# A change to a kernel

A Trainium2 kernel in raw Bass. Each change is traced through the code before it is run; then its result is given, and at the end why.

## The inputs

From the reference program:

~~~python
D_MODEL = 1024
BATCH = 1
SEQ = 1024
DEPTH = 1
HEAD_DIM = 64
N_HEADS = 4
BRANCH_W = N_HEADS * HEAD_DIM
N_BRANCH = 4
Q_BLOCK = 128
CMP_BLOCK = 32
SEL_BLOCK = 64
SEL_TOPK = 16
NSA_WINDOW = 512
SWA_WINDOW = 128
SWA_KV_HEADS = 2
RET_CHUNK = 128
RMS_EPS = 1e-6
LN_EPS = 1e-5
NEG_INF = -1e30
TINY = 1e-30
FORCED_SCORE = 1e4
IN_WIDTHS = (
    BRANCH_W, 6 * HEAD_DIM, 3 * N_HEADS, BRANCH_W,
    BRANCH_W, SWA_KV_HEADS * HEAD_DIM, SWA_KV_HEADS * HEAD_DIM, BRANCH_W,
    BRANCH_W, BRANCH_W, BRANCH_W, BRANCH_W,
    BRANCH_W, BRANCH_W, BRANCH_W, BRANCH_W,
)
IN_W = sum(IN_WIDTHS)
IN_OFFSETS = tuple(int(v) for v in np.cumsum(IN_WIDTHS)[:-1])
DEPTH_2 = 2
N_EVEN = (DEPTH_2 + 1) // 2
N_ODD = DEPTH_2 // 2
W_A = D_MODEL
CONV_K = 31
A_GROUPS = 8
H_B = 4
DQK_B = D_MODEL // (2 * H_B)
DV_B = D_MODEL // H_B
W_B = H_B * DV_B
CHUNK = 64
H_C = 8
QK_NOPE = 128
QK_ROPE = 64
V_HEAD = 128
Q_LORA = 3 * D_MODEL // 8
KV_LORA = D_MODEL // 4
W_C = H_C * V_HEAD
def setup_inputs(seed=0):
    out = dict(first_inputs(seed))
    for name, value in second_inputs(seed + 1).items():
        if name != "x":
            out[name + "_2"] = value
    return out
def setup_inputs(seed=0):
    import zlib
    import numpy as np
    out = dict(_drawn_inputs(seed))
    spreads = {}
    factors = {'cmp_pos': 6.573, 'sink': 8.0, 'even_gn_b_2': 4.138, 'odd_g_q_2': 8.0, 'odd_g_kv_2': 6.972}
    for name, (base, spread) in spreads.items():
        noise = np.random.default_rng([zlib.crc32(name.encode()), seed]).standard_normal(out[name].shape)
        drawn = base * np.exp(spread * noise) if base else spread * noise
        out[name] = jnp.asarray(drawn.astype(out[name].dtype))
    for name, factor in factors.items():
        out[name] = (out[name] * factor).astype(out[name].dtype)
    return out
~~~

## The kernel

This version passes the check below. Parts that the changes do not touch are left out, as marked.

~~~python
from contextlib import ExitStack
import numpy as np
import concourse.bass as bass
from concourse import mybir
P = 128
D = 1024
S = 1024
NT = S // P
HALF = 512
BLK = 8
HD = 64
NEG = -1e30
# ... lines 13 to 19 left out
ROPE = 64
# ... lines 21 to 40 left out
CONST = ["ident", "ones_d", "ones_c", "ones_h", "ones", "sum_neg", "neg", "mask_lt", "neg_ge",
         "cum_f", "cum_b", "neg_f", "neg_b", "rot", "ones_q", "ones_kv"]
CI = {n: i for i, n in enumerate(CONST)}
def build(nc, io, out, debug=None):
    ctx = ExitStack()
    with ctx:
# ... lines 47 to 60 left out
        ident = sb("ident", 120.5, [P, P])
# ... lines 62 to 74 left out
        ps = [nc.alloc_psum_tensor(f"ps{i}", [P, 2 * HALF], F32) for i in range(4)]
# ... lines 76 to 86 left out
        dve_own = sem("dve_own")
# ... lines 88 to 127 left out
        def link(eng, which, ins):
            c = own[which]
            eng.wait_ge(c.s, c.inc(ins))
# ... lines 131 to 133 left out
        def end_phase(eng, which):
            ended[which] += 1
            eng.drain().then_inc(phase_end, 1)
            eng.wait_ge(phase_end, 3 * ended[which])
# ... lines 138 to 154 left out
        def pe_gemm(pe, name, n, kt, hi, lo, k0=0, after=None):
# ... lines 156 to 160 left out
            def chunk(j, par):
                s = (n0 + par) % 2
                pe.wait_ge(w_split, n0 + 1 + j)
                for o in range(per):
# ... lines 165 to 168 left out
                    for k in range(kt):
                        b = (o * kt + k) * P
                        if after is not None and o == 0:
                            pe.wait_ge(after.lo_done, after.at['lo_done'] + k + 1)
# ... lines 173 to 186 left out
        def copy_half(eng, which, n, dst):
            def one(j, t):
                if which == "act":
                    eng.activation(dst[:, j, 0:HALF], t[:, 0:HALF], ACT.Copy).then_inc(evac_act, 1)
                else:
                    eng.tensor_copy(dst[:, j, HALF:S], t[:, HALF:S]).then_inc(evac_dve, 1)
# ... lines 193 to 203 left out
        class Norm:
            def __init__(self, name, src, n, ones, gcol, eps=RMS_EPS, shift=None, hi=None, lo=None, into=None,
# ... lines 206 to 209 left out
                self.added, self.squared, self.summed, self.rooted, self.scaled, self.hi_done, self.lo_done = (
                    shared(f"norm_{x}") for x in ("added", "squared", "summed", "rooted", "scaled", "hi", "lo"))
                split = n if hi is not None else 0
                self.at = since("norm", added=n + 2, squared=n, summed=1, rooted=1, scaled=split, hi_done=split,
                                lo_done=split)
            def start(self, v):
                v.memset(self.rt[:], 0.0).then_inc(self.added, 2)
            def square(self, act, k, par):
                act.wait_ge(self.added, self.at['added'] + 1 + k)
                act.activation(self.sq[:, par], self.src[:, k], ACT.Square).then_inc(self.squared, 1)
            def add(self, v, k, par):
                v.wait_ge(self.squared, self.at['squared'] + 1 + k)
                v.wait_ge(self.added, self.at['added'] + 2 + k)
                v.tensor_tensor(self.rt[:], self.rt[:], self.sq[:, par], ALU.add).then_inc(self.added, 1)
            def pe(self, pe):
                pe.wait_ge(self.added, self.at['added'] + self.n + 2)
# ... lines 226 to 229 left out
            def root(self, act):
                act.wait_ge(self.summed, self.at['summed'] + 1)
                act.activation(self.rt[:], ps[2][:], ACT.Sqrt, bias=eps_col(self.eps)).then_inc(self.rooted, 1)
            def invert(self, v):
                v.wait_ge(self.rooted, self.at['rooted'] + 1)
                link(v, "dve", v.reciprocal(self.rs[:], self.rt[:]))
            def split_act(self, act):
                for k in range(self.n):
                    act.wait_ge(self.scaled, self.at['scaled'] + k + 1)
# ... lines 239 to 241 left out
                    act.activation(self.hi[:, k], t, ACT.Copy).then_inc(self.hi_done, 1)
            def scale(self, v, k):
                dst = self.into[:, k] if self.hi is None else self.t[:, k % 2]
                return v.scalar_tensor_tensor(out=dst, in0=self.src[:, k], scalar=self.gcol[:, k:k + 1],
                                              in1=self.rs[:], op0=ALU.mult, op1=ALU.mult)
            def split_dve(self, v):
                def low(k):
                    v.wait_ge(self.hi_done, self.at['hi_done'] + k + 1)
                    v.tensor_tensor(self.lo[:, k], self.t[:, k % 2], self.hi[:, k].bitcast(F32),
                                    ALU.subtract).then_inc(self.lo_done, 1)
                for k in range(self.n):
                    if k >= 2:
                        low(k - 2)
                        v.wait_ge(self.lo_done, self.at['lo_done'] + k - 1)
# ... lines 256 to 271 left out
        class Chain:
            def __init__(self, first, second, keep_to, back=None):
                self.first, self.second, self.keep_to, self.back = first, second, keep_to, back
                self.ready = shared("chain_ready")
                self.at = since("chain", ready=NT)["ready"]
# ... lines 277 to 280 left out
            def act(self, act):
                self.first.root(act)
                for k in range(NT):
                    act.wait_ge(self.ready, self.at + k + 1)
# ... lines 285 to 322 left out
        class Split:
            def __init__(self, name, src, n, hi, lo):
                self.src, self.n, self.hi, self.lo = src, n, hi, lo
                self.hi_done, self.lo_done = shared("split_hi"), shared("split_lo")
                self.at = since("split", hi_done=n, lo_done=n)
            def act(self, act):
                for k in range(self.n):
                    act.activation(self.hi[:, k], self.src[:, k], ACT.Copy).then_inc(self.hi_done, 1)
            def dve(self, v):
                for k in range(self.n):
                    v.wait_ge(self.hi_done, self.at['hi_done'] + k + 1)
                    v.tensor_tensor(self.lo[:, k], self.src[:, k], self.hi[:, k].bitcast(F32),
                                    ALU.subtract).then_inc(self.lo_done, 1)
# ... lines 336 to 340 left out
        def load(act, dst, src):
            act.dma_start(dst, src).then_inc(aux, 16)
# ... lines 343 to 352 left out
        def act_mod(act):
# ... lines 354 to 359 left out
            load(act, ident[:], io["consts"][CI["ident"]])
# ... lines 361 to 388 left out
        class Soft:
# ... lines 390 to 394 left out
            def pe(self, pe, b=0, gb=0):
                U = self.units
                def scores(j):
# ... lines 398 to 401 left out
                    for h0 in range(0, u["L"], HALF):
                        h1 = min(u["L"], h0 + HALF)
                        n = len(u["qk"])
                        for x, (q, k) in enumerate(u["qk"]):
# ... lines 406 to 411 left out
                def values(j):
# ... lines 413 to 417 left out
                    for x, vv in enumerate(u["v"]):
# ... lines 419 to 424 left out
                for j, u in enumerate(U):
# ... lines 426 to 430 left out
                    for x in range(len(u["v"])):
                        mm = pe.transpose(ps[2][:, x * P:(x + 1) * P], self.T[:, j % 3, x * P:(x + 1) * P], ident[:])
# ... lines 433 to 436 left out
            def act(self, act, b=0):
# ... lines 438 to 450 left out
                for j, u in enumerate(U):
                    act.wait_ge(self.t_ready, b + j + 1)
                    w = len(u["v"]) * P
                    act.activation(self.PT[:, j % 2, 0:w], ps[2][:, 0:w], ACT.Copy).then_inc(self.pt_done, 1)
                    if j + 2 < len(U):
                        exp(j + 2)
            def dve(self, v, b=0, gb=0):
# ... lines 458 to 484 left out
                for j, u in enumerate(U):
# ... lines 486 to 525 left out
        def act_prepA(act):
# ... lines 527 to 535 left out
            act.activation(v_sel[:], ps[0][:].rearrange("p (t c) -> p t c", c=P)[:, :, HD:P], ACT.Copy)
            act.activation(proj[HD:P, 3], proj[0:HD, 3], ACT.Copy).then_inc(prepA, 1)
            act.wait_ge(prepA, 5)
            act.activation(v_win[:], ps[1][:].rearrange("p (t c) -> p t c", c=P)[:, :, HD:P], ACT.Copy)
            act.activation(proj[HD:P, 4], proj[0:HD, 4], ACT.Copy).then_inc(prepA, 1)
# ... lines 541 to 543 left out
            act.activation(vc[0:32, :], ps[2][0:32, 0:P], ACT.Copy)
            act.activation(kc2[0:HD, :], ps[3][0:HD, 0:32], ACT.Copy)
            act.activation(kc2[HD:P, :], ps[3][0:HD, 0:32], ACT.Copy).then_inc(prepA, 1)
# ... lines 547 to 558 left out
        def pe_prepA(pe):
            pe.wait_ge(prepA, 2)
            for t in range(NT):
                mm = pe.transpose(ps[0][:, t * P:(t + 1) * P], proj[:, 3, t * P:(t + 1) * P], ident[:])
            mm.then_inc(prepA, 1)
            pe.wait_ge(prepA, 4)
            for t in range(NT):
                mm = pe.transpose(ps[1][:, t * P:(t + 1) * P], proj[:, 4, t * P:(t + 1) * P], ident[:])
# ... lines 567 to 573 left out
            for t in range(NT):
                pe.transpose(ps[0][:, t * P:(t + 1) * P], gT[:, t * P:(t + 1) * P], ident[:])
# ... lines 576 to 614 left out
        def act_prepB(act):
# ... lines 616 to 619 left out
            act.activation(v_swa[:], ps[0][:].rearrange("p (t c) -> p t c", c=P), ACT.Copy)
            act.activation(proj[0:HD, 3], proj[HD:P, 2], ACT.Copy)
            link(act, "act", act.activation(proj[HD:P, 3], proj[HD:P, 2], ACT.Copy))
            act.activation(proj[HD:P, 2], proj[0:HD, 2], ACT.Copy)
            for z in (4, 5):
                act.activation(T3[:, z - 4], proj[:, z], ACT.Sigmoid)
        def pe_prepB(pe):
            for t in range(NT):
                mm = pe.transpose(ps[0][:, t * P:(t + 1) * P], proj[:, 3, t * P:(t + 1) * P], ident[:])
# ... lines 629 to 658 left out
        def act_prep_v(act, sm, zdst):
            for x in range(2):
                act.wait_ge(sm, x + 1)
                act.activation(v_nat[:, :, x * P:(x + 1) * P], ps[x][:].rearrange("p (t c) -> p t c", c=P), ACT.Copy)
# ... lines 663 to 666 left out
        def pe_prep_v(pe, sm):
            for x in range(2):
                for t in range(NT):
                    mm = pe.transpose(ps[x][:, t * P:(t + 1) * P], proj[:, 4 + x, t * P:(t + 1) * P], ident[:])
                mm.then_inc(sm, 1)
        def act_prepC(act):
            for dst, name in ((sum_neg, "sum_neg"), (negs, "neg"), (mask_lt, "mask_lt"), (neg_ge, "neg_ge")):
                load(act, dst[:], io["consts"][CI[name]])
# ... lines 675 to 679 left out
        def pe_stick(pe):
# ... lines 681 to 689 left out
            def sums(j):
# ... lines 691 to 693 left out
                for d in range(it + 1):
                    if d == 0:
                        pe.matmul(t[:, 0:P], ident[:], neg_ge[:], start=False, stop=False, skip_group_check=True)
# ... lines 697 to 827 left out
        def dve_ret(v):
            for j, (p, it, hh) in enumerate(units4):
# ... lines 830 to 848 left out
        def act_ret(act):
            for g in range(2 * NT):
                p, it, _ = units4[2 * g]
                act.wait_ge(ret_o, 2 * g + 2)
                act.activation(o_ret[:, p, it * P:(it + 1) * P], ps[3][:, g % 2 * HALF:g % 2 * HALF + P],
                               ACT.Copy).then_inc(ret_out, 1)
# ... lines 855 to 895 left out
        def act_out1(act):
            def one(j, t):
                act.activation(t[:, 0:2], t[:, 0:2], ACT.Copy)
            for k in range(NT):
                act.wait_ge(merged.lo_done, merged.at["lo_done"] + k + 1)
# ... lines 901 to 919 left out
        G_EPOST, G_OPRE, G_OPOST, G_GNG, G_GNB, G_CB, G_HN, G_Q, G_KV, G_BG, G_INV, G_ALT = (
# ... lines 921 to 963 left out
        def pe_gates(pe):
            pe.wait_ge(gp, 1)
            for t in range(NT):
                mm = pe.transpose(ps[0][:, t * P:(t + 1) * P], gT2[:, 0, t * P:(t + 1) * P], ident[:])
# ... lines 968 to 975 left out
            for d in range(2):
                for t in range(NT):
                    mm = pe.transpose(ps[2 + d][0:4, t * P:(t + 1) * P], a_col[:, d, t], ident[:])
            mm.then_inc(gp, 1)
            pe.wait_ge(gp, 9)
            for d in range(2):
                for t in range(NT):
                    x = (d * NT + t) * 4
                    mm = pe.transpose(ps[0][:, x:x + 4], Mrow[0:4, d, t * P:(t + 1) * P], ident[0:4, 0:4])
# ... lines 985 to 1023 left out
        class Lstm:
            def __init__(self, h):
# ... lines 1026 to 1029 left out
                self.at = since("lstm", bcast=1, turned=2, vn=2, diag=1, s=NT, p=NT, o=NT, o_out=NT, t=1, hn=1, f=2)
# ... lines 1031 to 1036 left out
            def act_w(self, act):
                h = self.h
                act.wait_ge(self.diag, self.at['diag'] + 1)
# ... lines 1040 to 1049 left out
            def dve_w(self, v):
                h = self.h
                v.wait_ge(self.bcast, self.at['bcast'] + 1)
# ... lines 1053 to 1059 left out
            def pe(self, pe):
                def sc(it):
                    if it >= 2:
                        pe.wait_ge(self.p, self.at['p'] + it - 1)
# ... lines 1064 to 1067 left out
                for x in range(2):
                    for t in range(NT):
                        mm = pe.transpose(ps[2 + x][:, t * P:(t + 1) * P], QKV[:, 2 + x, t * P:(t + 1) * P], ident[:])
                    mm.then_inc(self.turned, 1)
                sc(0)
                for it in range(NT):
                    if it + 1 < NT:
                        sc(it + 1)
                    pe.wait_ge(self.p, self.at['p'] + it + 1)
                    if it == 0:
                        pe.wait_ge(self.vn, self.at['vn'] + 2)
                    if it >= 2:
                        pe.wait_ge(self.o_out, self.at['o_out'] + it - 1)
# ... lines 1081 to 1087 left out
            def dve(self, v):
                h = self.h
                def probs(it):
                    v.wait_ge(self.s, self.at['s'] + it + 1)
                    if it >= 2:
                        v.wait_ge(self.o, self.at['o'] + it - 1)
# ... lines 1094 to 1103 left out
                def outs(it):
                    v.wait_ge(self.o, self.at['o'] + it + 1)
# ... lines 1106 to 1123 left out
                v.wait_ge(self.t, self.at['t'] + 1)
                link(v, "dve", v.reciprocal(rr8, ss8))
                v.tensor_tensor(hn, hn, rr8.unsqueeze(2).to_broadcast([P, NT, 256]), ALU.mult).then_inc(self.hn, 1)
            def act(self, act):
                for x in range(2):
                    act.wait_ge(self.turned, self.at['turned'] + x + 1)
                    act.activation(Vn[:, :, x * P:(x + 1) * P], ps[2 + x][:].rearrange("p (t c) -> p t c", c=P),
                                   ACT.Copy).then_inc(self.vn, 1)
                for it in range(NT):
                    act.wait_ge(self.o_out, self.at['o_out'] + it + 1)
                    link(act, "act", act.activation(lsq, hn[:, it], ACT.Square, accum_out=ss8[:, it:it + 1]))
                act.activation(ss8, ss8, ACT.Sqrt, bias=eps_col(RMS_EPS), scale=1.0 / 256).then_inc(self.t, 1)
            def pe_f(self, pe):
                n0 = CHUNK0[f"lstm{self.h}"] + 4
                pe_gemm(pe, n0, 2, 8, H_hi, H_lo)
                pe.wait_ge(self.hn, self.at['hn'] + 1)
                for x in range(2):
                    for t in range(NT):
                        mm = pe.transpose(ps[2 + x][:, t * P:(t + 1) * P], hn[:, t, x * P:(x + 1) * P], ident[:])
# ... lines 1143 to 1148 left out
            def dve_f(self, v):
                h, g0 = self.h, tiles["dve"]
                v.sem_inc(evac_dve, 2)
                for x in range(2):
                    v.wait_ge(evac_act, g0 + 3 + x)
                    v.wait_ge(self.f, self.at['f'] + x + 1)
# ... lines 1155 to 1187 left out
        def act_conv(act):
# ... lines 1189 to 1202 left out
            for c in range(NT + 1):
                b = 7 * (c - 1)
                if c < NT:
                    if c:
                        act.wait_ge(conv_tap, c)
                    for j in range(PE_TAPS):
                        k = CONV_K - PE_TAPS + j
                        ins = act.activation(diag[:, j], ident[:], ACT.Copy, scale=conv_w[:, c, k:k + 1])
# ... lines 1211 to 1229 left out
        def pe_conv(pe):
# ... lines 1231 to 1243 left out
            def mean(c, src, x, at):
                pe.wait_ge(gn_s, 7 * c + at)
# ... lines 1246 to 1311 left out
                link(v, "dve", ins)
                v.wait_ge(conv_tap, c + 1)
                v.tensor_tensor(acc[:], acc[:], ps[2][:], ALU.add).then_inc(gn_s, 1)
            for step in (centre, scale, leave):
                step(NT - 1)
            tiles["dve"] += 24
        split_a = Split("split_a", ya, NT, Z_hi, Z_lo)
        norm_ep = Norm("norm_ep", ACC, NT, ones_d, cols2[:, G_EPOST:G_EPOST + 8], into=ACC)
        norm_o = Norm("norm_o", ACC, NT, ones_d, cols2[:, G_OPRE:G_OPRE + 8], hi=H_hi, lo=H_lo)
        chain_o = Chain(norm_ep, norm_o, keep2, "x1")
        def dve_add(v, norm):
            def one(j, t):
                v.tensor_tensor(ACC[:, j], ACC[:, j], t[:], ALU.add).then_inc(evac_dve, 1)
                norm.add(v, j, 0 if t is ps[0] else 1)
            norm.start(v)
            each_tile(v, "dve", 8, one)
        def act_back(act, src, name):
            for k in range(NT):
                load(act, xk[:, k], src[k])
            back_at[name] = aux_n[0]
        class Silu:
            def __init__(self, name, x, n, t):
                self.x, self.n, self.t = x, n, t
                self.sig, self.used = sem(f"{name}_sig"), sem(f"{name}_used")
            def act(self, act):
                for k in range(self.n):
                    if k >= 2:
                        act.wait_ge(self.used, k - 1)
                    act.activation(self.t[:, k % 2], self.x[:, k], ACT.Sigmoid).then_inc(self.sig, 1)
            def dve(self, v):
                for k in range(self.n):
                    v.wait_ge(self.sig, k + 1)
                    v.tensor_tensor(self.x[:, k], self.x[:, k], self.t[:, k % 2], ALU.mult).then_inc(self.used, 1)
        L6 = sb("L6", V, [P, 6, S])
        FZ = sb("FZ", V + 53, [P, 8, S])
        o_sq = sb("o_sq", V + 24, [P, 2, S])
        o_t = sb("o_t", V + 32, [P, 2, S])
        o_rs = sb("o_rs", V + 40, [P, S])
        o_rt = sb("o_rt", V + 44, [P, S])
        ones_q = sb("ones_q", V + 48, [P, P])
        ones_kv = sb("ones_kv", V + 48.5, [P, P])
        CQ_hi = sb("CQ_hi", 0, [P, 3, S], F32R)
        CQ_lo = sb("CQ_lo", 12, [P, 3, S], F32R)
        CK_hi = sb("CK_hi", 24, [P, 2, S], F32R)
        CK_lo = sb("CK_lo", 32, [P, 2, S], F32R)
        cos2 = sb("cos2", 40, [P, S])
        sin2 = sb("sin2", 44, [P, S])
        KR_hh = sb("KR_hh", 48, [P, S], F32R)
        KR_lo = sb("KR_lo", V + 37, [P, S], F32R)
        QR_hl = sb("QR_hl", 56, [P, S], F32R)
        QN_hi = sb("QN_hi", 52, [P, S], F32R)
        QN_lo = sb("QN_lo", V + 41, [P, S], F32R)
        KN_hi = sb("KN_hi", 60, [P, S], F32R)
        KN_lo = sb("KN_lo", V + 45, [P, S], F32R)
        rp_i = sb("rp_i", V + 24, [P, S], I32)
        rp_a = sb("rp_a", V + 28, [P, S])
        rp_k = sb("rp_k", V + 32, [P, S])
        rp_r = sb("rp_r", V + 36, [P, S])
        rot = sb("rot", V + 52, [P, P])
        VT = sb("VT", V, [P, S])
        VN = sb("VN", V + 4, [P, NT, P])
        mT3 = sb("mT3", V + 8, [P, 3, S])
        QR = mT3[:, 2]
        mPT = sb("mPT", V + 20, [P, 2, S])
        rt1 = sb("rt1", V + 28, [P, S])
        rt2 = sb("rt2", V + 32, [P, S])
        mst = sb("mst", V + 36, [P, 3, 8])
        silu_c = Silu("silu_c", ACC, 8, o_sq)
        norm_q = Norm("norm_q", L6, 3, ones_q, cols2[:, G_Q:G_Q + 3], hi=CQ_hi, lo=CQ_lo, sq=o_sq, t=o_t, rs=o_rs, rt=o_rt)
        norm_kv = Norm("norm_kv", L6[:, 3:5], 2, ones_kv, cols2[:, G_KV:G_KV + 2], hi=CK_hi, lo=CK_lo, sq=o_sq, t=o_t,
                       rs=o_rs, rt=o_rt)
        norm_op = Norm("norm_op", ACC, NT, ones_d, cols2[:, G_OPOST:G_OPOST + 8], into=ACC)
        chain_out = Chain(norm_op, None, out, "x2")
        rope = sem("rope")
        TWO_PI_1, TWO_PI_2 = 6.28125, 1014.0 / 2 ** 19
        TWO_PI_3 = 2 * np.pi - TWO_PI_1 - TWO_PI_2
        ROUND = 1.5 * 2 ** 23
        PI = 3.1415925
        def act_rope(act):
            load(act, rp_i[:], io["positions_2"].to_broadcast([P, S]))
# ... lines 1392 to 1400 stand in the diff
            link(v, "dve", v.tensor_scalar(rp_a[:], rp_k[:], cols2[:, G_INV:G_INV + 1], None, ALU.mult))
            for x in range(2):
                if x:
                    v.wait_ge(rope, 3)
                link(v, "dve", v.tensor_scalar(rp_k[:], rp_a[:], 1 / (2 * np.pi), 0.25 * x, ALU.mult, ALU.add))
                link(v, "dve", v.tensor_scalar(rp_k[:], rp_k[:], ROUND, None, ALU.add))
                link(v, "dve", v.tensor_scalar(rp_k[:], rp_k[:], ROUND, None, ALU.subtract))
                link(v, "dve", v.scalar_tensor_tensor(out=rp_r[:], in0=rp_k[:], scalar=-TWO_PI_1, in1=rp_a[:],
                                                      op0=ALU.mult, op1=ALU.add))
                for c in (TWO_PI_2, TWO_PI_3):
                    link(v, "dve", v.scalar_tensor_tensor(out=rp_r[:], in0=rp_k[:], scalar=-c, in1=rp_r[:],
                                                          op0=ALU.mult, op1=ALU.add))
# ... lines 1413 to 1431 stand in the diff
                         qk=[(q[:, it * P:(it + 1) * P], k) for q, k in (
                             (QN_hi, KN_hi), (QN_hi, KN_lo), (QN_lo, KN_hi),
                             (QR_hl, KR_hh), (QR_hl[0:ROPE], KR_lo[0:ROPE]))],
                         v=[VN[:, t] for t in range(NT)], it=it,
                         o=lambda g: ps[3][:, g % 2 * HALF:g % 2 * HALF + P]) for it in range(NT)]
        mla_head = [None]
        def mla_fin(v, g, u):
            z = ACC[:, mla_head[0], u["it"] * P:(u["it"] + 1) * P]
            return v.tensor_tensor(z, ps[3][:, g % 2 * HALF:g % 2 * HALF + P], z, ALU.mult)
        softM = Soft("mla", unitsM(None), mT3, mPT, mst, mla_fin)
        m_pre, m_vn, m_qr, m_rot, m_rope, m_qh = (
            sem(x) for x in ("m_pre", "m_vn", "m_qr", "m_rot", "m_rope", "m_qh"))
        def pe_mla(pe):
            n0, g0 = CHUNK0["mla"], tiles["pe"]
            with pe.Fori(0, H_C) as i:
                for o, (ch, b0, kt, hi, lo) in enumerate(((0, 0, 3, CQ_hi, CQ_lo), (0, 3, 3, CQ_hi, CQ_lo),
                                                          (0, 6, 2, CK_hi, CK_lo), (1, 0, 2, CK_hi, CK_lo))):
                    s = (n0 + ch) % 2
                    if b0 == 0:
                        pe.wait_ge(w_split, 2 * i + (n0 + ch + 1))
                    pe.wait_ge(evac_act, 4 * i + (g0 + o + 1))
                    pe.wait_ge(evac_dve, 4 * i + (g0 + o + 1))
                    if o == 2:
                        for h in range(2):
                            mm = pe.matmul(ps[2][:, h * HALF:(h + 1) * HALF], rot[:],
                                           QR[:, h * HALF:(h + 1) * HALF], start=True, stop=True)
                        mm.then_inc(m_rot, 1)
                    for k in range(kt):
                        b = (b0 + k) * P
                        for h in range(2):
                            mm = mm3(pe, ps[(g0 + o) % 2][:, h * HALF:(h + 1) * HALF], w_hi[s][:, b:b + P],
                                     w_lo[s][:, b:b + P], hi[:, k, h * HALF:(h + 1) * HALF],
                                     lo[:, k, h * HALF:(h + 1) * HALF], k == 0, k == kt - 1,
                                     opens=b0 == 0 and k == 0 and h == 0)
                    mm.then_inc(out_ready, 1)
                pe.wait_ge(evac_act, 4 * i + (g0 + 6))
                pe.wait_ge(evac_dve, 4 * i + (g0 + 6))
                for t in range(NT):
                    mm = pe.transpose(ps[3][:, t * P:(t + 1) * P], VT[:, t * P:(t + 1) * P], ident[:])
                mm.then_inc(m_pre, 1)
                pe.wait_ge(m_vn, i + 1)
                pe.wait_ge(m_qr, i + 1)
                softM.pe(pe, 8 * i, 8 * i)
                pe.wait_ge(softM.o_out, 8 * i + 8)
            tiles["pe"] += 4 * H_C
        def act_mla(act):
            g0 = tiles["act"]
            r = slice(0, ROPE)
            with act.Fori(0, H_C) as i:
                for o, (dst, w) in enumerate(((QR, HALF), (QN_hi, S), (KN_hi, S), (VT, HALF))):
                    if o == 3:
                        act.wait_ge(m_rope, i + 1)
                        act.activation(QR_hl[r], rt1[r], ACT.Copy).then_inc(m_qh, 1)
                    act.wait_ge(out_ready, 4 * i + (g0 + o + 1))
                    act.activation(dst[:, 0:w], ps[(g0 + o) % 2][:, 0:w], ACT.Copy).then_inc(evac_act, 1)
                act.wait_ge(m_pre, i + 1)
                act.activation(VN[:], ps[3][:].rearrange("p (t c) -> p t c", c=P), ACT.Copy).then_inc(m_vn, 1)
                softM.act(act, 8 * i)
            tiles["act"] += 4 * H_C
        def dve_mla(v):
            g0 = tiles["dve"]
            c = own["dve"]
            r = slice(0, ROPE)
            def half(i, o, dst):
                v.wait_ge(out_ready, 4 * i + (g0 + o + 1))
                v.tensor_copy(dst[:, HALF:S], ps[(g0 + o) % 2][:, HALF:S]).then_inc(evac_dve, 1)
            def low(i, o, hi, lo):
                v.wait_ge(evac_act, 4 * i + (g0 + o + 3))
                v.tensor_tensor(lo[:], ps[(g0 + o) % 2][:], hi[:].bitcast(F32), ALU.subtract).then_inc(evac_dve, 1)
            with v.Fori(0, H_C) as i:
                c.enter(i, 17)
                mla_head[0] = i
                half(i, 0, QR)
                low(i, 1, QN_hi, QN_lo)
                v.wait_ge(m_rot, i + 1)
                v.tensor_tensor(rt1[r], QR[r], cos2[r], ALU.mult)
                link(v, "dve", v.tensor_tensor(rt2[r], ps[2][r], sin2[r], ALU.mult))
                v.tensor_tensor(rt1[r], rt1[r], rt2[r], ALU.add).then_inc(m_rope, 1)
                low(i, 2, KN_hi, KN_lo)
                v.wait_ge(m_qh, i + 1)
                v.tensor_tensor(QR_hl[ROPE:P], rt1[r], QR_hl[r].bitcast(F32), ALU.subtract).then_inc(m_qr, 1)
# ... lines 1513 to 1537 left out
        def act_fft1(act):
            for t in range(NT):
                act.wait_ge(fu, t + 1)
                act.activation(uv(UV_hi, t), ps[t % 2][:].rearrange("p (g x c) -> p x g c", g=4, x=2),
                               ACT.Copy).then_inc(fu_hi, 1)
# ... lines 1543 to 1582 left out
                v.wait_ge(ft_hi, g + 1)
                v.tensor_tensor(FT_lo[:, g], FT[:, g], FT_hi[:, g].bitcast(F32), ALU.subtract)
        def act_dft(act):
            act.wait_ge(ft_lo, 5)
            for g in range(4):
                act.activation(FT_hi[:, g], FT[:, g], ACT.Copy).then_inc(ft_hi, 1)
        def dve_fd(v):
            def one(j, t):
                v.tensor_tensor(FZ[:, 4 + j], FZ[:, 4 + j], t[:], ALU.mult).then_inc(evac_dve, 1)
            each_tile(v, "dve", 4, one)
        split_d = Split("split_d", FZ[:, 4:8], 4, YD_hi, YD_lo)
        stop = (debug or {}).get("stop", "")
        done = sem("out_stored")
        def dump(act):
            n = 0
            for name, t in (debug or {}).get("dump", lambda l: [])(locs).items():
                act.dma_start(debug["outs"][name], t).then_inc(done, 16)
                n += 16
            act.wait_ge(done, n)
        locs = dict(locals())
        @block.tensor
        def _(pe):
            pe.sem_inc(slot_free, 1)
            norm1.pe(pe)
            pe_mod(pe)
            for b in "ABCD":
                pe_gemm(pe, "proj" + b, PROJ[b], 8, H_hi, H_lo, after=norm1 if b == "A" else None)
                end_phase(pe, "pe")
                if b == "A":
                    pe_prepA(pe)
                    end_phase(pe, "pe")
                    softA.pe(pe)
                elif b == "B":
                    pe_prepB(pe)
                    end_phase(pe, "pe")
                    softB.pe(pe)
                elif b == "C":
                    pe_prep_v(pe, prepC)
                    end_phase(pe, "pe")
                    pe_stick(pe)
                else:
                    pe_prep_v(pe, prepD)
                    end_phase(pe, "pe")
                    pe_ret(pe)
                end_phase(pe, "pe")
                pe_gemm(pe, "br" + b, 2, 2, Ya_hi, Ya_lo, after=ysplit[b])
                end_phase(pe, "pe")
                pe_gemm(pe, "merge" + b, 8, 8, H_hi, H_lo)
                end_phase(pe, "pe")
                if stop == b:
                    return
            pe_gemm(pe, "out1", 8, 8, Y_hi, Y_lo, after=merged)
            chain_e.pe(pe)
            if stop == "block1":
                return
            pe_gemm(pe, "gates", 1, 8, H_hi, H_lo, after=norm_e)
            end_phase(pe, "pe")
            pe_gates(pe)
            end_phase(pe, "pe")
            for l in lstm:
                l.pe_w(pe)
                pe_gemm(pe, CHUNK0[f"lstm{l.h}"], 4, 8, H_hi, H_lo)
                end_phase(pe, "pe")
                l.pe(pe)
                l.pe_f(pe)
                end_phase(pe, "pe")
            if stop == "lstm":
                return
            pe_gemm(pe, "out_b", 8, 8, Y_hi, Y_lo, after=split_b)
            end_phase(pe, "pe")
            pe_conv(pe)
            end_phase(pe, "pe")
            pe_gemm(pe, "out_a", 8, 8, Z_hi, Z_lo, after=split_a)
            chain_o.pe(pe)
            if stop == "even":
                return
            pe_gemm(pe, "zc", 8, 8, H_hi, H_lo, after=norm_o)
            end_phase(pe, "pe")
            pe_gemm(pe, "lat", 6, 8, H_hi, H_lo)
# ... lines 1662 to 1672 stand in the diff
            pe_gemm(pe, "out_c", 8, 8, Z_hi, Z_lo, after=split_c)
            end_phase(pe, "pe")
            pe_fft1(pe)
            end_phase(pe, "pe")
            pe_dft(pe)
            end_phase(pe, "pe")
            pe_gemm(pe, "fd", 2, 4, FT_hi, FT_lo)
            end_phase(pe, "pe")
            pe_gemm(pe, "out_d", 4, 4, YD_hi, YD_lo, after=split_d)
            chain_out.pe(pe)
        @block.scalar
        def _(act):
            act.sem_inc(evac_act, 2)
            act_mod(act)
            norm1.act(act)
            for b in "ABCD":
                copy_half(act, "act", PROJ[b], proj)
                end_phase(act, "act")
                if b == "A":
                    act_prepA(act)
                    end_phase(act, "act")
                    softA.act(act)
                elif b == "B":
                    act_prepB(act)
                    end_phase(act, "act")
                    softB.act(act)
                elif b == "C":
                    act_prepC(act)
                    end_phase(act, "act")
                    act_stick(act)
                else:
                    act_prepD(act)
                    end_phase(act, "act")
                    act_ret(act)
                end_phase(act, "act")
                ysplit[b].act(act)
                copy_half(act, "act", 8, R)
                end_phase(act, "act")
                act_merge(act)
                end_phase(act, "act")
                if stop == b:
                    dump(act)
                    return
            merged.act(act)
            act_out1(act)
            chain_e.act(act)
            if stop == "block1":
                dump(act)
                return
            copy_half(act, "act", 1, gT2)
            end_phase(act, "act")
            act_gates(act)
            end_phase(act, "act")
            for l in lstm:
                l.act_w(act)
                copy_half(act, "act", 4, QKV)
                end_phase(act, "act")
                l.act(act)
                l.act_f(act)
                end_phase(act, "act")
            split_b.act(act)
            if stop == "lstm":
                dump(act)
                return
            copy_half(act, "act", 8, ACC)
            load(act, conv_w[:], io["conv_w"])
            load(act, ones_c[:], io["consts"][CI["ones_c"]])
            act.wait_ge(aux, aux_n[0])
            end_phase(act, "act")
            act_conv(act)
            end_phase(act, "act")
            split_a.act(act)
            act.wait_ge(split_a.lo_done, split_a.at["lo_done"] + NT)
            act_back(act, keep1, "x1")
            act_squares(act, norm_ep)
            chain_o.act(act)
            act.wait_ge(kept, kept_n[0])
            if stop == "even":
                dump(act)
                return
            copy_half(act, "act", 8, ACC)
            end_phase(act, "act")
# ... lines 1755 to 1770 stand in the diff
            split_c.act(act)
            copy_half(act, "act", 8, ACC)
            load(act, dft_c[:], io["dft_c"])
            act.wait_ge(aux, aux_n[0])
            end_phase(act, "act")
            act_fft1(act)
            silu_d.act(act)
            end_phase(act, "act")
            act_dft(act)
            end_phase(act, "act")
            act_gemm_none(act, 4)
            end_phase(act, "act")
            split_d.act(act)
            act.wait_ge(split_d.lo_done, split_d.at["lo_done"] + 4)
            act_back(act, keep2, "x2")
            act_squares(act, norm_op)
            chain_out.act(act)
            act.wait_ge(kept, kept_n[0])
        @block.vector
        def _(v):
            v.sem_inc(evac_dve, 2)
            dve_mod(v)
            norm1.invert(v)
            norm1.split_dve(v)
            for b in "ABCD":
                copy_half(v, "dve", PROJ[b], proj)
                end_phase(v, "dve")
                if b == "A":
                    dve_prepA(v)
                    end_phase(v, "dve")
                    dve_silu(v, 5)
                    v.drain()
                    softA.dve(v)
                elif b == "B":
                    end_phase(v, "dve")
                    dve_silu(v, 4)
                    v.drain()
                    softB.dve(v)
                elif b == "C":
                    end_phase(v, "dve")
                    dve_silu_cd(v, PT2)
                    v.drain()
                    dve_stick(v)
                else:
                    end_phase(v, "dve")
                    dve_silu_cd(v, zsig)
                    v.drain()
                    dve_ret(v)
                end_phase(v, "dve")
                ysplit[b].dve(v)
                copy_half(v, "dve", 8, R)
                end_phase(v, "dve")
                dve_merge(v, b == "A")
                end_phase(v, "dve")
                if stop == b:
                    return
            merged.dve(v)
            dve_out1(v)
            chain_e.dve(v)
            if stop == "block1":
                return
            copy_half(v, "dve", 1, gT2)
            end_phase(v, "dve")
            dve_gates(v)
            end_phase(v, "dve")
            for l in lstm:
                l.dve_w(v)
                copy_half(v, "dve", 4, QKV)
                end_phase(v, "dve")
                l.dve(v)
                l.dve_f(v)
                end_phase(v, "dve")
            split_b.dve(v)
            if stop == "lstm":
                return
            copy_half(v, "dve", 8, ACC)
            end_phase(v, "dve")
            dve_conv(v)
            end_phase(v, "dve")
            split_a.dve(v)
            dve_add(v, norm_ep)
            chain_o.dve(v)
            if stop == "even":
                return
            v.wait_ge(kept, 16 * 2 * NT)
            copy_half(v, "dve", 8, ACC)
            end_phase(v, "dve")
# ... lines 1858 to 1870 stand in the diff
            split_c.dve(v)
            copy_half(v, "dve", 8, ACC)
            end_phase(v, "dve")
            dve_fft1(v)
            silu_d.dve(v)
            end_phase(v, "dve")
            dve_dft(v)
            end_phase(v, "dve")
            dve_fd(v)
            end_phase(v, "dve")
            split_d.dve(v)
            v.wait_ge(split_d.lo_done, split_d.at["lo_done"] + 4)
            dve_add(v, norm_op)
            chain_out.dve(v)
def _blocks(w):
    k, n = w.shape
    return w.reshape(k // P, P, n // P, P).transpose(2, 0, 1, 3).reshape(-1, P, P)
def _pad_cols(w, n):
    return np.concatenate([w, np.zeros((w.shape[0], n - w.shape[1]), w.dtype)], axis=1)
def _chunks(blocks):
    b = np.concatenate(blocks, axis=0)
    assert b.shape[0] % BLK == 0
    return b.reshape(-1, BLK, P, P).transpose(0, 2, 1, 3).reshape(-1, P, BLK * P)
def _dft():
    n = np.arange(S)
    a = 2 * np.pi * (np.outer(n, n) % S) / S
    m = np.arange(P)
    b = 2 * np.pi * (np.outer(m, m) % P) / P
    scale = 1.0 / np.sqrt(float(S * P))
    return (np.cos(a).astype(np.float32), np.sin(a).astype(np.float32),
            (np.cos(b) * scale).astype(np.float32), (-np.sin(b) * scale).astype(np.float32))
def _stream(i, dft_cos, dft_sin):
    w_in = i["w_in"][0]
    out = {}
    z = lambda a, b: w_in[:, a:b]
    a_kv = 256
    order = {
        "A": [z(0, 256), z(a_kv, a_kv + 128), z(a_kv + 128, a_kv + 256), z(a_kv + 256, a_kv + 384), z(652, 908),
              _pad_cols(z(640, 652), P)],
        "B": [z(908, 1676)], "C": [z(1676, 2700)], "D": [z(2700, 3724)],
    }
    for n, b in enumerate("ABCD"):
        out["proj" + b] = _blocks(np.concatenate(order[b], axis=1))
        out["br" + b] = _blocks(i["w_br"][0, n])
        out["merge" + b] = _blocks(i["w_merge"][0, n])
    out["out1"] = _blocks(i["w_out"][0])
    we = i["even_w_in_2"][0]
    out["gates"] = _blocks(_pad_cols(we[:, 7168:7184], P))
    for h in range(H_B):
        out[f"lstm{h}"] = _blocks(np.concatenate(
            [we[:, 3072 + 128 * h:3200 + 128 * h], we[:, 3584 + 128 * h:3712 + 128 * h],
             we[:, 4096 + 256 * h:4352 + 256 * h], we[:, 5120 + 256 * h:5376 + 256 * h],
             we[:, 6144 + 256 * h:6400 + 256 * h]], axis=1))
    wo = i["even_w_out_2"][0]
    out["out_b"] = _blocks(wo[1024:])
    out["conv"] = _blocks(np.concatenate(
        [we[:, g + 128 * c:g + 128 * c + 128] for c in range(8) for g in (1024, 0, 2048)], axis=1))
    out["out_a"] = _blocks(wo[:1024])
    wd = i["odd_w_in_2"][0]
    out["zc"] = _blocks(wd[:, 1216:2240])
    out["lat"] = _blocks(np.concatenate([wd[:, 0:640], _pad_cols(wd[:, 640:704], P)], axis=1))
    out["fin"] = _blocks(np.concatenate([wd[:, 704:1216], wd[:, 2240:2752]], axis=1))
    uq, ukv = i["odd_w_uq_2"][0], i["odd_w_ukv_2"][0]
    mla = []
    for h in range(H_C):
        q = uq[:, 192 * h:192 * h + 192]
        kv = ukv[:, 256 * h:256 * h + 256]
        mla += [_blocks(_pad_cols(q[:, 128:], P)), _blocks(q[:, :128]), _blocks(kv[:, :128]), _blocks(kv[:, 128:]),
                np.zeros((6, P, P), np.float32)]
    out["mla"] = np.concatenate(mla)
    wc = i["odd_w_out_2"][0]
    out["out_c"] = _blocks(wc[:1024])
    out["dft"] = np.concatenate([dft_cos[:, :HALF], dft_sin[:, :HALF]], axis=1).reshape(NT, P, BLK, P).transpose(
        0, 2, 1, 3).reshape(-1, P, P)
    out["fd"] = _blocks(i["odd_w_fd_2"][0])
    out["out_d"] = _blocks(wc[1024:])
    for name, n in STREAM:
        assert out[name].shape[0] == n * BLK, (name, out[name].shape, n)
    pad = [np.zeros((BLK * (N_CHUNKS_PADDED - N_CHUNKS), P, P), np.float32)]
    return _chunks([out[name] for name, _ in STREAM] + pad)
def _consts():
    r, c = np.arange(P)[:, None], np.arange(P)[None, :]
    z = np.zeros((P, P))
    rot = z.copy()
    for k in range(32):
        rot[k + 32, k] = -1
        rot[k, k + 32] = 1
    m = {
        "ident": np.eye(P), "ones_d": z + 1.0 / D, "ones_c": z + 1.0 / P, "ones_h": (r // HD == c // HD) / HD,
        "ones": z + 1, "sum_neg": -1.0 * (r >= c), "neg": z - 1, "mask_lt": r < c, "neg_ge": NEG * (r >= c),
        "cum_f": r <= c, "cum_b": r >= c, "neg_f": NEG * (r > c), "neg_b": NEG * (r < c), "rot": rot, "ones_q": z + 1.0 / 384, "ones_kv": z + 1.0 / 256,
# ... lines 1962 to 1994 left out
def layout2(i, cc, cs, col):
    inv = np.float32(10000.0) ** (-np.arange(0, ROPE, 2, dtype=np.float32) / np.float32(ROPE))
# ... lines 1997 to 2022 left out
~~~

## The check

Each version is built for the chip and then run in the instruction-level simulator with its race detector on. The run must end, and the outputs must be finite and agree with the reference within bounds. A version can fail by a data race, a semaphore race, a deadlock, NaN or inf, wrong values, a read of memory that it has not written, or a refusal by the build. The simulator fills memory that was never written with NaN and refuses most reads of bytes that still belong to an earlier tile.

## Change 1, to the kernel above

~~~diff
--- before.py
+++ after.py
@@ -1392,9 +1392,12 @@
             load(act, rot[:], io["consts"][CI["rot"]])
             act.wait_ge(aux, aux_n[0])
             act.drain().then_inc(rope, 1)
-            for x, dst in enumerate((sin2, cos2)):
+            for x, dst in enumerate((o_rs, o_rt)):
                 act.wait_ge(rope, 2 * x + 2)
                 act.activation(dst[:], rp_r[:], ACT.Sin).then_inc(rope, 1)
+        def act_tables(act):
+            act.activation(sin2[:], o_rs[:], ACT.Copy)
+            act.activation(cos2[:], o_rt[:], ACT.Copy).then_inc(rope, 1)
         def dve_rope(v):
             v.wait_ge(rope, 1)
             link(v, "dve", v.tensor_copy(rp_k[:], rp_i[:]))
@@ -1413,19 +1416,22 @@
                 if x:
                     link(v, "dve", v.tensor_scalar(rp_r[:], rp_r[:], np.pi / 2, None, ALU.add))
                 v.tensor_scalar(rp_r[:], rp_r[:], PI, -PI, ALU.min, ALU.max).then_inc(rope, 1)
-            v.wait_ge(rope, 6)
+        def dve_key(v):
+            v.wait_ge(rope, 7)
+            v.wait_ge(norm_kv.lo_done, norm_kv.at["lo_done"] + 2)
             r = slice(0, ROPE)
             v.tensor_tensor(rp_a[r], L6[r, 5], cos2[r], ALU.mult)
-            link(v, "dve", v.tensor_tensor(rp_k[r], ps[2][r], sin2[r], ALU.mult))
+            link(v, "dve", v.tensor_tensor(rp_k[r], ps[3][r], sin2[r], ALU.mult))
             link(v, "dve", v.tensor_tensor(rp_a[r], rp_a[r], rp_k[r], ALU.add))
             v.tensor_copy(KR_hh[ROPE:P], rp_a[r])
             link(v, "dve", v.tensor_copy(KR_hh[r], rp_a[r]))
             v.tensor_tensor(KR_lo[r], rp_a[r], KR_hh[r].bitcast(F32), ALU.subtract)
         def pe_rope(pe):
-            pe.wait_ge(rope, 5)
             for h in range(2):
-                mm = pe.matmul(ps[2][0:ROPE, h * HALF:(h + 1) * HALF], rot[0:ROPE, 0:ROPE],
+                mm = pe.matmul(ps[3][0:ROPE, h * HALF:(h + 1) * HALF], rot[0:ROPE, 0:ROPE],
                                L6[0:ROPE, 5, h * HALF:(h + 1) * HALF], start=True, stop=True)
+            pe.wait_ge(rope, 6)
+            mm = pe.transpose(ps[1][:, 0:P], rot[:], ident[:])
             mm.then_inc(rope, 1)
         def unitsM(dst):
             return [dict(scale=192.0 ** -0.5, first=True, last=True, start=True, stop=True, L=S, rel=None,
@@ -1662,11 +1668,9 @@
             end_phase(pe, "pe")
             pe_gemm(pe, "fin", 8, 8, H_hi, H_lo)
             end_phase(pe, "pe")
+            pe_rope(pe)
             norm_q.pe(pe)
-            end_phase(pe, "pe")
             norm_kv.pe(pe)
-            end_phase(pe, "pe")
-            pe_rope(pe)
             end_phase(pe, "pe")
             pe_mla(pe)
             end_phase(pe, "pe")
@@ -1755,16 +1759,15 @@
             silu_c.act(act)
             copy_half(act, "act", 6, L6)
             end_phase(act, "act")
+            act_rope(act)
             copy_half(act, "act", 8, FZ)
             load(act, ones_q[:], io["consts"][CI["ones_q"]])
             load(act, ones_kv[:], io["consts"][CI["ones_kv"]])
             act.wait_ge(aux, aux_n[0])
             end_phase(act, "act")
+            act_tables(act)
             norm_q.act(act)
-            end_phase(act, "act")
             norm_kv.act(act)
-            end_phase(act, "act")
-            act_rope(act)
             end_phase(act, "act")
             act_mla(act)
             end_phase(act, "act")
@@ -1858,13 +1861,13 @@
             silu_c.dve(v)
             copy_half(v, "dve", 6, L6)
             end_phase(v, "dve")
+            dve_rope(v)
             copy_half(v, "dve", 8, FZ)
             end_phase(v, "dve")
+            v.wait_ge(rope, 6)
             norm_q.dve(v)
-            end_phase(v, "dve")
             norm_kv.dve(v)
-            end_phase(v, "dve")
-            dve_rope(v)
+            dve_key(v)
             end_phase(v, "dve")
             dve_mla(v)
             end_phase(v, "dve")
~~~

### Trace

1. The diff, hunk by hunk.
- `act_rope`: Sin now goes to `o_rs` (V+40..44 KiB) and `o_rt` (V+44..48) instead of `sin2` (44..48) and `cos2` (40..44). New `act_tables` copies them across and increments `rope`.
- `dve_rope` ends early. New `dve_key` waits for `rope` 7 and `norm_kv.lo_done`, and reads `ps[3]` where `ps[2]` stood.
- `pe_rope`: loses its wait for 5, writes `ps[3]`, waits for 6, transposes `rot` into `ps[1][:, 0:P]`, increments `rope`.
- Tensor: `pe_rope` moves before the norms, and two `end_phase` calls go.
- Scalar: `act_rope` moves before the FZ copies, `act_tables` before `norm_q`, and two `end_phase` calls go.
- Vector: `dve_rope` before the FZ copies, `wait_ge(rope, 6)` before `norm_q`, `dve_key` last, and two `end_phase` calls go.

2. Phase counts. Each engine calls `end_phase` after L6, after fin and after the norm and rope work. Each loses exactly two, so `phase_end` targets of `3 * ended[which]` still agree across the three engines.

3. The values of `rope`, by hand. ACT drains: 1. DVE waits 1, and its x=0 clamp gives 2. ACT waits 2, Sin gives 3. DVE at x=1 waits 3 and gives 4. ACT waits 4, gives 5. After the phase end `act_tables` gives 6. PE waits 6, gives 7. DVE waits 6 before `norm_q` and 7 in `dve_key`. Every increment is ordered behind the one before it, so no wait can be met by a different increment. Nothing in 1 to 5 needs PE.

4. Can the fin phase stall? PE runs `pe_gemm "fin"`, whose tiles need ACT and DVE evacuation. Those engines reach the FZ copies only after the rope work, which rests on each other and on DMAs alone. PE merely stands by. The printed lines show no cycle.

5. Memory in the fin phase. fin still reads `H_hi` and `H_lo`, whose addresses are left out. The Sin targets avoid low SBUF and lie at V+40..48. `rp_i`, `rp_a`, `rp_k`, `rp_r` fill V+24..40, L6 ends at V+24, `ones_q` and `ones_kv` take V+48..49, `rot` V+52..52.5, FZ starts at V+53. No two of these overlap. `silu_c` used `o_sq` at V+24..32, but the phase end after L6 precedes the `rp_i` load. The second Sin may still read `rp_r` while DVE copies FZ; different bytes, no trouble.

6. Is `rp_r` overwritten under the first Sin? At x=1 DVE begins with `v.wait_ge(rope, 3)`, which the first Sin raises on completion.

7. `act_tables` reads `o_rs` and `o_rt`, written by the same engine. The phase end puts `eng.drain()` and a wait between, so the data has landed. `sin2` and `cos2` at 40..48 are written after PE has drained fin. CK_lo ends at 40 and KR_hh starts at 48, so neither table is hit by the norm outputs.

8. Suspicion: does `norm_q` clobber `o_rt` before it is copied? `start` does `v.memset(self.rt[:], 0.0)`, and `rt` is `o_rt`. DVE waits for `rope` 6 first, which the second Copy raises. The first Copy, reading `o_rs`, has no increment of its own; the Trainium skill's PSUM page describes ScalarE's queue as strict FIFO, and the first write to `o_rs` is `invert`, which waits for `rooted`. ACT issues that root after several squares that themselves depend on DVE. Ordered.

9. The removed barrier between `norm_q` and `norm_kv`, which share sq, t, rs, rt and `ps[2]`. Call the `added` base B. `norm_q`: start gives B+2, three adds give B+5, PE waits B+5. For `norm_kv` the base is B+5: `square(0)` waits B+6, which only kv's own start (B+7) meets. `square(1)` waits B+7, the same. PE waits B+9. So neither ACT nor PE touches the shared buffers before kv's start, which DVE issues after its `norm_q` work.
- `o_rt`: PE's read ends before `summed`, ACT's root before `rooted`, and DVE's reciprocal is linked. The memset follows all three.
- `ps[2]`: the root read finishes before `rooted`, hence before kv's start and kv's PE sum.
- `o_t`: ACT's Copy reads slot k % 2 and raises `hi_done`; `low(k)` waits for it. The tail of `split_dve` is left out, but `lo_done` is counted as n, so all three lows belong to it. kv's scale comes later.
- `o_sq`: the three adds are DVE work counted in `added` before kv's squares.
The overlap is held by data counters, without the phase barrier.

10. The order of `since` bases: built norm_q, norm_kv, norm_op, and run in that order as before.

11. PE's new start. L6 slot 5 was completed two phases back, `rot` was loaded and `aux` awaited before ACT's phase end. `ps[3]` has no user in the printed norm lines. Output is 64 partitions, 512 columns each in two banks: legal, with `start=True`. The transpose of `rot` takes fp32 [128,128] into `ps[1]` columns 0..127, in one bank. All of `rot` is written, and `ident` is still used later by `pe_mla`. `ps[0]` and `ps[1]` were evacuated before the phase end; nobody reads `ps[1]` now, and `pe_mla` reopens with a start.

12. The increment now sits on the transpose rather than on the matmuls. Does `rope` 7 still cover `ps[3]`? The Trainium skill's TensorE page says matmuls complete in program order, and a transpose is such a matmul. It covers both halves.

13. `dve_key` in its new position. `rp_a[r]` at V+28 overlays `o_sq[:,1]`, whose reads are DVE adds long past. `rp_k[r]` at V+32 overlays `o_t[:,0]`; `KR_lo` at V+37..41 overlays `o_t[:,1]` and the head of `o_rs`. `wait_ge(norm_kv.lo_done, at + 2)` proves both lows done, hence both ACT copies and both scales. L6 slot 5 is outside `L6[:, 3:5]` and unmodified. The first product is not linked itself, but the second is, before the sum reads both. `ps[3]` is read on partitions 0..63 with `sin2` and the output also starting at 0; one PSUM input only. PE at this time has finished `ps[3]`; the kv sum uses `ps[2]`, a different bank.

14. Values. Both tables hold the same sines and cosines after an fp32 Copy; `ps[3]` holds the same rotation. `sin2` gets x=0 and `cos2` x=1, as before. `pe_mla` reads `KR_hh`, `KR_lo` after the closing phase end, and `QN_lo`/`KN_lo` overwrite V+41..49 only then. `c.enter(i, 17)` counts links inside the loop, which is untouched.

15. Weighing. The riskiest new access is kv's and the key's reuse of `o_t`, `o_rt` and `ps[2]` without barriers, closed by the `added` base wait and by `v.wait_ge(norm_kv.lo_done, ...)`; the staged tables are closed by `v.wait_ge(rope, 6)`. No fault was found. Residual risk lies in left-out lines such as the body of `Norm.dve`. The forecast is that the version will pass.

Verdict before the run: it passes the check (chance of passing: 88 in 100).

### Result

The version passed the check.

## Why change 1 passed

A near version failed with a data race:

~~~text
RaceCondition: Single-core race (core 0)
WRITE(rp_k_233) without proper synchronization with prior op READ(o_t_213) which is DVE instruction #2136, but this WRITE is only synchronized with DVE instructions through #2135.
Prior Instruction I-17953 : DVE TensorTensor wait:S[norm_hi]>=28 out=[dt.float32r@CK_lo_221_set:[[2048, 128], [1, 1024]]] in=[dt.float32@o_t_213_set:[[2048, 128], [1, 1024]], dt.float32@CK_hi_220_set:[[2048, 128], [1, 1024]]] op=AluOpType.subtract  update:S[norm_lo]++1
[cut]
~~~

From that version to this one:

~~~diff
--- before.py
+++ after.py
@@ -1419,4 +1419,5 @@
         def dve_key(v):
             v.wait_ge(rope, 7)
+            v.wait_ge(norm_kv.lo_done, norm_kv.at["lo_done"] + 2)
             r = slice(0, ROPE)
             v.tensor_tensor(rp_a[r], L6[r, 5], cos2[r], ALU.mult)
~~~

The removed `end_phase` after `norm_kv` used to drain the Vector engine before the key work. Now `dve_key` follows `norm_kv.dve(v)` directly, and its scratch overlays the norm's: `rp_k` at V+32 to V+36 is `o_t[:, 0]`.

The last reads of `o_t` are the `low(k)` subtractions, `v.tensor_tensor(self.lo[:, k], self.t[:, k % 2], ...)`. `v.wait_ge(rope, 7)` says nothing about them, because `rope` 7 comes from PE in `pe_rope`, before PE has waited for anything of the norms.

The near version lacks only `v.wait_ge(norm_kv.lo_done, norm_kv.at["lo_done"] + 2)`. Its message names a WRITE of `rp_k_233` against a READ of `o_t_213` by DVE #2136, which writes `CK_lo_221` and updates `norm_lo`, with the write synchronized only through #2135. By the overlap it is likely `low(0)`. With the line, both subtractions must have completed.

The deciding rule is in the message: a later write on the Vector engine needs a wait or an explicit drain that covers the earlier read, and queue order does not count. The shared norm scratch is held by the `added` counts: base B, `norm_q` ends at B+5, kv's `square(0)` needs B+6 and PE needs B+9. How the chip would treat the near version was not run.

The trace in hindsight. Step 13 decided it: it places `rp_k` over `o_t[:,0]` and closes the overlap with the `lo_done` wait. 

Step 9 is thin at `o_t`: "kv's scale comes later" is queue order, and `norm_q`'s `low(2)` reads slot 0, which kv's scale 0 writes. What closes it is likely `link(v, "dve", v.reciprocal(...))` in kv's `invert`, a wait on a later Vector instruction. The order of calls inside `Norm.dve` is left out, as are the tail of `split_dve`, which step 9 names as unseen, and the addresses of `H_hi`, named in step 5. The pass settles these for the simulator only.

To carry over. When a phase barrier between a norm and later work on the same engine is removed, list the later scratch that overlays the norm's buffers, and find for each the wait or explicit drain that covers the last reader, even when reader and writer share a queue.
